# A change to a kernel

A Trainium2 kernel in raw Bass. Each change is traced through the code before it is run; then its result is given, and at the end why.

## The inputs

From the reference program:

~~~python
D_MODEL = 1024
BATCH = 1
SEQ = 256
DEPTH = 2
NORM_EPS = 1e-6
D_FF = 2816
FFN_RES_SCALE = 0.5
CONV_K = 4
SSD_HEADS = 16
SSD_HEAD_DIM = 64
SSD_WIDTH = SSD_HEADS * SSD_HEAD_DIM
SSD_GROUPS = 2
SSD_STATE = 128
SSD_CHUNK = 128
SSD_XBC = SSD_WIDTH + 2 * SSD_GROUPS * SSD_STATE
LRU_WIDTH = 1024
LRU_BLOCKS = 16
LRU_BLOCK_DIM = LRU_WIDTH // LRU_BLOCKS
LRU_C = 8.0
HYB_IN = SSD_WIDTH + SSD_XBC + SSD_HEADS + LRU_WIDTH + LRU_WIDTH
HYB_SPLITS = (SSD_WIDTH,
              SSD_WIDTH + SSD_XBC,
              SSD_WIDTH + SSD_XBC + SSD_HEADS,
              SSD_WIDTH + SSD_XBC + SSD_HEADS + LRU_WIDTH)
HYB_OUT = SSD_WIDTH + LRU_WIDTH
DIFF_HEADS = 8
DIFF_HEAD_DIM = 64
DIFF_WIDTH = DIFF_HEADS * 2 * DIFF_HEAD_DIM
Q_BLOCK = 128
ROPE_THETA = 500000.0
ROT_DIM = DIFF_HEAD_DIM // 4
N_EVEN = (DEPTH + 1) // 2
N_ODD = DEPTH // 2
kernel_name = "hybrid_ssd_rglru_diffattn_macaron"
~~~

The reference program's inputs, by name, type and shape:

~~~text
x: float32 [1, 256, 1024]
norm_ff1: float32 [2, 1024]
ffn1_gate: float32 [2, 1024, 2816]
ffn1_up: float32 [2, 1024, 2816]
ffn1_down: float32 [2, 2816, 1024]
norm_mix: float32 [2, 1024]
norm_ff2: float32 [2, 1024]
ffn2_gate: float32 [2, 1024, 2816]
ffn2_up: float32 [2, 1024, 2816]
ffn2_down: float32 [2, 2816, 1024]
hyb_w_in: float32 [1, 1024, 4624]
ssd_conv_w: float32 [1, 4, 1536]
ssd_conv_b: float32 [1, 1536]
ssd_dt_bias: float32 [1, 16]
ssd_a_log: float32 [1, 16]
ssd_d: float32 [1, 16]
ssd_norm: float32 [1, 1024]
lru_conv_w: float32 [1, 4, 1024]
lru_conv_b: float32 [1, 1024]
lru_w_ra: float32 [1, 16, 64, 64]
lru_b_ra: float32 [1, 1024]
lru_w_ix: float32 [1, 16, 64, 64]
lru_b_ix: float32 [1, 1024]
lru_lambda: float32 [1, 1024]
hyb_w_out: float32 [1, 2048, 1024]
dif_w_qkv: float32 [1, 1024, 3072]
dif_lq1: float32 [1, 64]
dif_lk1: float32 [1, 64]
dif_lq2: float32 [1, 64]
dif_lk2: float32 [1, 64]
dif_subln: float32 [1, 128]
dif_w_o: float32 [1, 1024, 1024]
final_norm: float32 [1024]
~~~

## The kernel

This version passes the check below. Parts that the changes do not touch are left out, as marked.

~~~python
import math
from contextlib import ExitStack
import numpy as np
import concourse.bass as bass
from concourse import mybir
P = 128
D, T, FF = 1024, 256, 2816
DT, FT = D // P, FF // P
TC = T // P
F32, F32R, BF16 = mybir.dt.float32, mybir.dt.float32r, mybir.dt.bfloat16
ALU, ACT, AX = mybir.AluOpType, mybir.ActivationFunctionType, mybir.AxisListType.X
EPS = 1e-6
# ... lines 13 to 19 left out
NX, NL = XBC // P, LW // P
# ... lines 21 to 30 left out
for _name, _n in (("norm_ff1", 16), ("norm_mix", 16), ("norm_ff2", 16), ("final_norm", 8), ("ssd_conv_w", 4 * NX),
                  ("ssd_conv_b", NX), ("lru_conv_w", 4 * NL), ("lru_conv_b", NL), ("lru_b_ra", NL), ("lru_b_ix", NL),
                  ("lru_lambda", NL), ("ssd_norm", 8), ("ssd_d", 8), ("dif_subln", 1)):
# ... lines 34 to 48 left out
def trunk(nc, a, out, phases=PHASES):
    ctx = ExitStack()
    with ctx:
# ... lines 52 to 72 left out
        psum = ctx.enter_context(nc.psum_tensor("psum", [P, 8, 512], F32))
        banks = [psum[:, i, :] for i in range(8)]
# ... lines 75 to 229 left out
        def begin_hi(act, p0, k, before, ring_full=True):
# ... lines 231 to 237 left out
        def read_out(eng, pair):
# ... lines 239 to 245 left out
            elif kind == "ffn":
                eng.wait_ge(s_gu, hidden_before(n) + j + 1)
            elif kind == "hyb":
                eng.wait_ge(s_pr, j + 1)
            elif j < AH:
# ... lines 251 to 414 left out
        def ffn_tensor(pe, n, i):
# ... lines 416 to 430 left out
            def first_pair():
                hi, lo = (part.rearrange("p s (k m) -> p s k m", k=DT) for part in (whi[:, 0:2, 0:SLOT_IN], wlo[:, 0:2, 0:SLOT_IN]))
                for i, (k0, k1) in enumerate(PARTS):
# ... lines 434 to 438 left out
                    elif i == 1:
# ... lines 440 to 473 left out
        def ffn_scalar(act, n, i, before):
# ... lines 475 to 519 left out
            for e in range(DT):
# ... lines 521 to 529 left out
                if n + 1 < len(phases) and phases[n + 1][0] == "hyb":
                    if e == 3:
                        lambda_exp_of_lru(act)
                    elif e == 4:
# ... lines 534 to 540 left out
        def ffn_vector(dve, n, i, before):
# ... lines 542 to 597 left out
            for e in range(DT):
# ... lines 599 to 607 left out
                if n + 1 < len(phases) and phases[n + 1][0] == "hyb":
                    if e == 2:
                        lambda_args(dve)
                    elif e == 4:
                        lambda_u(dve)
                    elif e == 5:
# ... lines 614 to 634 left out
        s_hw = sem("s_hw")
        s_zero = sem("s_zero")
        s_wdt = sem("s_wdt")
        s_wdh = sem("s_wdh")
        s_edge = sem("s_edge")
        s_sel = sem("s_sel")
        s_pr = sem("s_pr")
        s_cv = sem("s_cv")
        s_tap = sem("s_tap")
        s_xc = sem("s_xc")
        s_dtp = sem("s_dtp")
        s_lmx = sem("s_lmx")
        s_lme = sem("s_lme")
        s_lmu = sem("s_lmu")
        s_lml = sem("s_lml")
        s_lm = sem("s_lm")
        s_hrow = sem("s_hrow")
        s_hrp = sem("s_hrp")
        s_arow = sem("s_arow")
        s_dtx = sem("s_dtx")
        s_dtt = sem("s_dtt")
        s_spx = sem("s_spx")
        s_spe = sem("s_spe")
        s_spu = sem("s_spu")
        s_spl = sem("s_spl")
        s_sp = sem("s_sp")
        s_sums = sem("s_sums")
        s_cs = sem("s_cs")
        s_cbo = sem("s_cbo")
        s_tokp = sem("s_tokp")
        s_tok = sem("s_tok")
        s_cbp = sem("s_cbp")
        s_cb = sem("s_cb")
        s_xtp = sem("s_xtp")
        s_xt = sem("s_xt")
        s_seg = sem("s_seg")
        s_er = sem("s_er")
        s_csd = sem("s_csd")
        s_csb = [sem(f"s_csb{i}") for i in range(4)]
        s_dec = sem("s_dec")
        s_m = sem("s_m")
        s_y = sem("s_y")
        s_yr = sem("s_yr")
        s_sz = sem("s_sz")
        s_yg = sem("s_yg")
        s_ysq = sem("s_ysq")
        s_ysum = sem("s_ysum")
        s_yrms = sem("s_yrms")
        s_yrb = sem("s_yrb")
        s_yn = sem("s_yn")
        s_gp = sem("s_gp")
        s_gs = sem("s_gs")
        s_ix = sem("s_ix")
        s_at = sem("s_at")
        s_v = sem("s_v")
        s_u = sem("s_u")
        s_a2 = sem("s_a2")
        s_mu = sem("s_mu")
        s_hl = sem("s_hl")
        s_gl = sem("s_gl")
        s_yb = sem("s_yb")
        s_yhi = sem("s_yhi")
        s_ylo = sem("s_ylo")
        s_bhi = sem("s_bhi")
        s_blo = sem("s_blo")
        def grid(at, n, width=T):
            return arena[:, at:at + n * width].rearrange("p (n t) -> p n t", n=n)
        xbc = grid(0, NX)
        xtok = grid(3072, TC, LW)
        sz = grid(5120, NL)
        lrw = arena[:, 7168:9216].rearrange("p (t g m) -> p t g m", t=NL, g=2)
        lx_hi = grid(9216, 4)
        lr, li, la = (grid(10240, 4), grid(7168, 4)), (grid(11264, 4), grid(8192, 4)), (grid(12288, 4), xbc[:, 8:12, :])
        pad = arena[:, 13312:13312 + 4 * (T + 3)].rearrange("p (b m t) -> p b m t", b=2, m=2)
        cbm = grid(14348, 2, 3 * P)
# ... lines 710 to 715 stand in the diff
        dt_parts = arena[0:2 * HEADS, 3584:3584 + 2 * T].rearrange("p (g t) -> p g t", g=2)
        cs = arena[0:HEADS, 16012:16268]
        erows = hid[:, 8:12, :, :].rearrange("p a b t -> p (a b t)").bitcast(F32).rearrange("p (n t) -> p n t", n=HEADS)
        csb = hid[:, 0:8, :, :].rearrange("p a b t -> p (a b) t").bitcast(F32)
        dt_rows = arena[0:HEADS, 9216:9216 + T]
        head_diag = arena[0:HEADS, 9472:9472 + 2 * HEADS].rearrange("p (k h) -> p k h", k=2)
        a_row = arena[:, 9504:9504 + HEADS]
        X_, E_, U_, L_, D_, M_, DTA, DTN = (arena[:, 9536 + 32 * k:9568 + 32 * k] for k in range(8))
        head_rows = banks[6][:, 0:2 * HEADS]
        dt_tok = banks[5][:, 2 * HEADS:4 * HEADS]
        tok = small[:, 0:80]
        sum_tok = banks[5][:, 4 * HEADS:7 * HEADS]
        sum_rows = banks[3][0:HEADS, 0:T]
        lam8 = small[:, 80:88]
        lt = [small[:, 88 + 8 * k:96 + 8 * k] for k in range(6)]
        arms = small[:, 136:138]
# ... lines 732 to 742 stand in the diff
            return xbc[:, 8 + t, :] if t < 4 else lx_hi[:, t - 4, :]
        CONV = [8, 9, 10, 11, 0, 1, 2, 3, 4, 5, 6, 7]
        OUT_BLOCKS = [(d, q) for q in range(2) for d in range(DT)]
        def out_sum(d):
            return banks[(5, 7, 6, 4, 2, 3, 0, 1)[d]][:, 0:T]
        def column(name, c):
            return vec[:, VEC[name] + c:VEC[name] + c + 1]
        cb_ps = psum[:, 6:8, :]
        XT_BANK = (4, 2, 7, 7)
        GATE_BANK = (3, 4, 2, 5)
        def chain(eng, semaphore):
            done = [0]
            def link(ins):
                ins.then_inc(semaphore, 1)
                done[0] += 1
                eng.wait_ge(semaphore, done[0])
            return link
        def softplus_ratio(dve, link, u, d, m):
            link(dve.tensor_scalar(d, u, -1.0, None, ALU.add))
            link(dve.tensor_scalar(m, d, 0.0, None, ALU.is_equal))
            link(dve.tensor_tensor(d, d, m, ALU.add))
            link(dve.reciprocal(d, d))
        def softplus_end(dve, link, x, e, l, d, m, out_):
            link(dve.tensor_tensor(l, l, m, ALU.add))
            link(dve.tensor_tensor(e, e, d, ALU.mult))
            link(dve.tensor_tensor(l, l, e, ALU.mult))
            link(dve.scalar_tensor_tensor(out_, x, 0.0, l, ALU.max, ALU.add))
        def lambda_args(dve):
            dve.wait_ge(s_vec, 16)
            dve.tensor_scalar(lt[0], vec[:, VEC["lru_lambda"]:VEC["lru_lambda"] + NL], -1.0, None,
                              ALU.mult).then_inc(s_lmx, 1)
        def lambda_exp_of_lru(act):
            act.wait_ge(s_lmx, 1)
            act.activation(lt[1], lt[0], ACT.Abs).then_inc(s_lme, 1)
            act.wait_ge(s_lme, 1)
            act.activation(lt[1], lt[1], ACT.Exp, scale=-1.0).then_inc(s_lme, 1)
        def lambda_u(dve):
            dve.wait_ge(s_lme, 2)
            dve.tensor_scalar(lt[2], lt[1], 1.0, None, ALU.add).then_inc(s_lmu, 1)
        def lambda_ln_of_lru(act):
            act.wait_ge(s_lmu, 1)
            act.activation(lt[3], lt[2], ACT.Ln).then_inc(s_lml, 1)
        def lambda_value_of_lru(dve):
            link = chain(dve, s_lm)
            dve.wait_ge(s_lmu, 1)
            softplus_ratio(dve, link, lt[2], lt[4], lt[5])
            dve.wait_ge(s_lml, 1)
            softplus_end(dve, link, lt[0], lt[1], lt[3], lt[4], lt[5], lam8)
            link(dve.tensor_scalar(lam8, lam8, 8.0, None, ALU.mult))
            link(dve.tensor_scalar(nlam8, lam8, -1.0, None, ALU.mult))
        def conv_tile(ct):
            if ct < NX:
                return xbc[:, CONV[ct], :], "ssd_conv", NX, CONV[ct]
            return lx(ct - NX), "lru_conv", NL, ct - NX
        def hyb_weights(pool):
            pool.memset(arena[:, 7168:9216], 0.0).then_inc(s_zero, 1)
            pool.wait_ge(s_zero, 1)
            for g, name in enumerate(("lru_w_ra", "lru_w_ix")):
                w = a[name][0].rearrange("(t q) i j -> q i t j", q=2)
                for q in range(2):
                    pool.dma_start(lrw[64 * q:64 * q + 64, :, g, 64 * q:64 * q + 64], w[q]).then_inc(s_hw, 16)
            pool.dma_start(wdt, a["hyb_w_in"][0][:, COL_DT:COL_DT + HEADS].rearrange("(k p) m -> p k m", p=P)
                           ).then_inc(s_hw, 16)
        def hyb_sync(sp, n, i):
            b = 2 * first[n]
            w_in, w_out = a["hyb_w_in"][0], a["hyb_w_out"][0]
            cols = [COL_XBC + P * t for t in CONV] + [COL_XB + P * t for t in range(NL)]
            cols += [COL_Z + P * t for t in range(NL)] + [COL_GATE + P * t for t in range(NL)]
            for j, c in enumerate(cols):
                if j == 18:
                    sp.wait_ge(s_cs, 1)
                    sp.dma_start(cs_rows[:, 0:T], cs).then_inc(s_csd, 16)
                    sp.wait_ge(s_er, 1)
                    sp.dma_start(cs_rows[:, T:T + P], dt_rows[:, 0:P]).then_inc(s_csd, 16)
                    sp.wait_ge(s_csd, 32)
                if j in (18, 20, 22, 24):
                    q = (j - 18) // 2
                    rows = cs_rows[4 * q:4 * q + 4, 0:T].unsqueeze(0).to_broadcast([P, 4, T])
                    sp.dma_start(csb[:, 4 * q:4 * q + 4, :], rows).then_inc(s_csb[q], 16)
                    rows = cs_rows[4 * q:4 * q + 4, T:T + P].unsqueeze(0).to_broadcast([P, 4, P])
                    sp.dma_start(erows[:, 4 * q:4 * q + 4, :], rows).then_inc(s_csb[q], 16)
                load(sp, b, b % RING, w_in[:, c:c + P].rearrange("(k p) m -> p k m", p=P), DT)
                b += 1
            for d, q in OUT_BLOCKS:
                load(sp, b, b % RING, w_out[q * LW:(q + 1) * LW, d * P:(d + 1) * P]
                     .rearrange("(k p) m -> p k m", p=P), DT)
                b += 1
        def hyb_tensor(pe, n, i):
            p0 = first[n]
            def dt_product():
                pe.wait_ge(s_wdt, 1)
                for k in range(DT):
                    mm = pe.matmul(banks[3][0:2 * HEADS, :], wdt_parts[:, k, :], xn[:, k, :, :],
                                   start=k == 0, stop=k == DT - 1)
                mm.then_inc(s_dtp, 1)
            def rows_of_heads():
                pe.wait_ge(s_hrow, 1)
                pe.matmul(head_rows, ones[0:HEADS, :], head_diag.rearrange("p k h -> p (k h)"), start=True,
                          stop=True).then_inc(s_hrp, 1)
            def dt_to_tokens():
                pe.wait_ge(s_dtx, 1)
                pe.wait_ge(s_sel, 1)
                for c in range(TC):
                    for g in range(2):
                        mm = pe.matmul(dt_tok[:, c * HEADS:(c + 1) * HEADS], dt_parts[:, g, c * P:(c + 1) * P], part_sum,
                                       start=g == 0, stop=g == 1)
                mm.then_inc(s_dtt, 1)
            def sums_of_dt():
                pe.wait_ge(s_sp, 10)
                for c in range(TC):
                    pe.matmul(sum_rows[:, c * P:(c + 1) * P], DTA[:, c * HEADS:(c + 1) * HEADS], tri, start=True, stop=True)
                pe.matmul(sum_tok[:, 0:2 * HEADS], tri, DTA, start=True, stop=True)
                pe.matmul(sum_tok[:, 2 * HEADS:], tri, DTN[:, 0:HEADS], start=True, stop=False)
                pe.matmul(sum_tok[:, 2 * HEADS:], ones, DTA[:, 0:HEADS], start=False, stop=True).then_inc(s_sums, 1)
            def c_dot_b():
                pe.wait_ge(s_xc, 4)
                pe.wait_ge(s_rms, n + 1)
                for g in range(2):
                    bm, cm, out_ = xbc[:, 8 + g, :], xbc[:, 10 + g, :], cb_ps[:, g, :]
                    pe.matmul(out_[:, 0:T], bm[:, 0:P], cm, start=True, stop=True)
                    mm = pe.matmul(out_[:, T:T + P], bm[:, P:T], cm[:, P:T], start=True, stop=True)
                mm.then_inc(s_cbp, 1)
            def x_to_tokens(g):
                pe.wait_ge(s_xc, 6 + 2 * g)
                if g == 2:
                    pe.wait_ge(s_cb, 1)
                    pe.wait_ge(s_cbo, 1)
                elif g == 3:
                    pe.wait_ge(s_xt, 3)
                for c in range(TC):
                    for m in range(2):
                        mm = pe.transpose(banks[XT_BANK[g]][:, (2 * c + m) * P:(2 * c + m + 1) * P],
                                          xbc[:, 2 * g + m, c * P:(c + 1) * P], ident)
                mm.then_inc(s_xtp, 1)
            def head_y(hd):
# ... lines 878 to 888 stand in the diff
                          stop=True).then_inc(s_y, 1)
            def lru_gates(t):
                if t == 0:
                    pe.wait_ge(s_hw, 80)
                pe.wait_ge(s_tap, 3 * (NX + t - t % 2) + 5 + t % 2)
                if t == 0:
                    pe.wait_ge(s_cs, 1)
                    pe.wait_ge(s_xt, 1)
                elif t == 2:
                    pe.wait_ge(s_xt, 2)
                    pe.wait_ge(s_tok, 1)
                elif t >= 4:
                    pe.wait_ge(s_gs, 2 * (t - 3))
                o = banks[GATE_BANK[t % 4]]
                pe.matmul(o[:, 0:T], lrw[:, t, 0, :], lx(t), start=True, stop=True)
                pe.matmul(o[:, T:2 * T], lrw[:, t, 1, :], lx(t), start=True, stop=True).then_inc(s_gp, 1)
            def group_sums():
                pe.wait_ge(s_gs, 2 * NL)
                for t in range(NL):
                    g = t // 4
                    if t % 2 == 0:
                        pe.wait_ge(s_ysq, t // 2 + 1)
                    mm = pe.matmul(banks[3 + g][:, 0:T], ones, sz[:, t, :], start=t % 4 == 0, stop=t % 4 == 3)
                    if t % 4 == 3:
                        mm.then_inc(s_ysum, 1)
            after = {s: [] for s in range(18)}
            middle = {s: [] for s in range(18)}
            after[0] += [rows_of_heads]
            middle[1] += [dt_product]
            after[1] += [dt_to_tokens]
            middle[5] += [sums_of_dt]
# ... lines 920 to 927 stand in the diff
            for j in range(18):
                read_out(pe, p0 + j - 2)
                for m in range(2):
                    b = 2 * (p0 + j) + m
                    for part in early_tiles(n) if j + m == 0 else (None,):
                        multiply(pe, b, b % RING, DT, xn, 0, half(p0 + j, m),
                                 need=(lambda t: pe.wait_ge(s_xlo, DT * n + t + 1)) if j + m == 0 else None, part=part)
                    for task in middle[j] if m == 0 else ():
                        task()
                if j == 0:
                    token_sums(pe, n)
                for task in after[j]:
                    task()
            def ready(t):
                pe.wait_ge(s_ylo if t < 8 else s_blo, t % 8 + 1)
            def out_block(k, part=None):
                d, q = OUT_BLOCKS[k]
                if q == 0 and d in (6, 7):
                    read_out(pe, p0 + 10 + d)
                b = 2 * (p0 + 18) + k
                multiply(pe, b, b % RING, DT, hid, 8 * q, out_sum(d), start=q == 0, stop=q == 1,
                         need=ready if d == 0 else None, part=part)
            for part in (range(0, 4), range(4, 8)):
                for k in range(2):
                    out_block(k, part)
            for k in range(2, DT):
                out_block(k)
            for part in (range(0, 4), range(4, 6), range(6, 8)):
                for k in range(DT, DT + RING):
                    out_block(k, part)
            for k in range(DT + RING, 2 * DT):
                out_block(k)
        def hyb_scalar(act, n, i, before):
            p0 = first[n]
            def conv_first(j):
                act.wait_ge(s_pr, j + 1)
                for m in range(2):
                    o, name, _, c = conv_tile(2 * j + m)
                    k3 = (NX if name == "ssd_conv" else NL) * 3
                    act.activation(o, pad[:, j % 2, m, 3:3 + T], ACT.Identity, scale=column(name + "_w", k3 + c),
                                   bias=column(name + "_b", c)).then_inc(s_cv, 1)
            def conv_silu(j):
                for m in range(2):
                    act.wait_ge(s_tap, 6 * j + 5 + m)
                    o = conv_tile(2 * j + m)[0]
                    act.activation(o, o, ACT.Silu).then_inc(s_xc, 1)
            def softplus_exp():
                act.wait_ge(s_hrp, 1)
                act.activation(a_row, head_rows[:, HEADS:], ACT.Exp).then_inc(s_arow, 1)
                act.wait_ge(s_spx, 1)
                act.activation(E_, X_, ACT.Abs).then_inc(s_spe, 1)
                act.wait_ge(s_spe, 1)
                act.activation(E_, E_, ACT.Exp, scale=-1.0).then_inc(s_spe, 1)
            def softplus_ln():
                act.wait_ge(s_spu, 1)
                act.activation(L_, U_, ACT.Ln).then_inc(s_spl, 1)
            def take_sums():
                act.wait_ge(s_sums, 1)
                act.activation(cs, sum_rows, ACT.Copy).then_inc(s_cs, 1)
                act.activation(tok[:, 2 * HEADS:], sum_tok, ACT.Copy).then_inc(s_tok, 1)
            def factors():
                act.activation(dt_rows[:, 0:P], sum_rows[:, P:T], ACT.Exp).then_inc(s_er, 1)
                act.wait_ge(s_tok, 1)
                act.activation(tok[:, 64:80], tok[:, 64:80], ACT.Exp).then_inc(s_tok, 1)
            def take_cb_off():
                act.wait_ge(s_cbp, 1)
                act.activation(cbm[:, :, P:T], cb_ps[:, :, P:T], ACT.Copy).then_inc(s_cbo, 1)
# ... lines 995 to 1002 stand in the diff
                for q in range(2):
                    hd = 2 * m + q
                    for c in range(TC):
                        act.activation(v[:, q, 2 * P * c:2 * P * c + P], csb[:, hd, c * P:(c + 1) * P], ACT.Relu, scale=-1.0,
                                       bias=tok[:, 32 + 16 * c + hd:33 + 16 * c + hd]).then_inc(s_seg, 1)
                act.wait_ge(s_seg, 4 * m + 4)
                d = diagonal(v)
                act.activation(d, d, ACT.Exp, scale=-1.0).then_inc(s_dec, 1)
            def gates(t):
                act.wait_ge(s_gp, t + 1)
                o = banks[GATE_BANK[t % 4]]
                k = t // 4
                if t == 4:
                    act.wait_ge(s_gp, NL)
                act.activation(lr[k][:, t % 4, :], o[:, 0:T], ACT.Sigmoid, bias=column("lru_b_ra", t)).then_inc(s_gs, 1)
                act.activation(li[k][:, t % 4, :], o[:, T:2 * T], ACT.Sigmoid,
                               bias=column("lru_b_ix", t)).then_inc(s_gs, 1)
            def decay_of_lru(t):
                k = t // 4
                if t % 4 == 0:
# ... lines 1023 to 1028 stand in the diff
                act.wait_ge(s_at, 8 * k + 4)
                act.activation(lr[k][:, t % 4, :], lr[k][:, t % 4, :], ACT.Tanh, scale=lam8[:, t:t + 1]).then_inc(s_at, 1)
            def square_of_lru():
                act.wait_ge(s_ix, 2)
                act.wait_ge(s_at, 16)
                act.activation(lxb(1), la[1], ACT.Square).then_inc(s_a2, 1)
            def mult_of_lru(k):
                act.wait_ge(s_v, k + 2)
                act.activation(lr[k], lr[k], ACT.Sqrt, scale=SQRT_UP).then_inc(s_mu, 1)
            def silu_z(k):
                act.wait_ge(s_pr, 12 + 2 * k)
                v = sz[:, 4 * k:4 * k + 4, :]
                act.activation(v, v, ACT.Silu).then_inc(s_sz, 1)
            def gelu(k):
                act.wait_ge(s_pr, 15 + k)
                v = gate_of(k)
                act.activation(v, v, ACT.Gelu_apprx_tanh).then_inc(s_gl, 1)
            def square_y(k):
                act.wait_ge(s_yg, k + 1)
                act.activation(sz[:, 2 * k:2 * k + 2, :], xbc[:, 2 * k:2 * k + 2, :], ACT.Square).then_inc(s_ysq, 1)
            def lru_hi(k):
                act.wait_ge(s_yb, k + 1)
                for m in range(2):
                    act.activation(hid[:, 8 + 2 * k + m, 0, :], gate_of(k)[:, m, :], ACT.Copy).then_inc(s_bhi, 1)
            def group_rms(g):
                act.wait_ge(s_ysum, g + 1)
                act.activation(ygr[:, g, :], banks[3 + g][:, 0:T], ACT.Sqrt, scale=1.0 / 512,
                               bias=eps[:, 0:1]).then_inc(s_yrms, 1)
            def convert_hi_half(j, m):
                b = 2 * (p0 + j) + m
                split_hi(act, b, b % RING, DT, b // RING)
            def y_hi(t):
                act.wait_ge(s_yn, t + 1)
                act.activation(hid[:, t, 0, :], xbc[:, t, :], ACT.Copy).then_inc(s_yhi, 1)
            todo = {s: [] for s in range(26)}
            todo[4] += [softplus_ln]
            for j in range(10):
                todo[j + 2] += [lambda j=j: conv_first(j)]
            todo[3] += [softplus_exp]
            todo[7] += [take_cb_off]
            for j in range(6):
                todo[max(j + 3, 4)] += [lambda j=j: conv_silu(j)]
            todo[6] += [take_sums]
            todo[6] += [factors]
            for m in range(8):
                todo[8 + m] += [lambda m=m: decay(m)]
            todo[12] += [lambda t=t: gates(t) for t in range(4)]
            todo[13] += [lambda t=t: decay_of_lru(t) for t in range(4)] + [lambda t=t: tanh_of_lru(t) for t in range(4)]
            todo[14] += [lambda t=t: gates(t) for t in range(4, 8)]
            todo[15] += [lambda: convert_hi_half(16, 0), lambda: silu_z(0), lambda: silu_z(1), lambda: convert_hi_half(16, 1)]
            todo[16] += [lambda: square_y(0), lambda: square_y(1), lambda: square_y(2)]
            todo[16] += [lambda: convert_hi_half(17, 0), lambda: square_y(3), lambda: convert_hi_half(17, 1)]
            todo[17] += [lambda: group_rms(0), lambda: group_rms(1)] + [lambda t=t: y_hi(t) for t in range(4)]
            todo[17] += [lambda: convert_hi_half(18, 0), lambda: convert_hi_half(18, 1), lambda: mult_of_lru(0)]
            todo[18] += [lambda t=t: y_hi(t) for t in range(4, NL)]
            todo[19] += [lambda t=t: decay_of_lru(t) for t in range(4, 8)]
            todo[19] += [lambda: convert_hi_half(20, 0), lambda: convert_hi_half(20, 1)]
            todo[19] += [lambda t=t: tanh_of_lru(t) for t in range(4, 8)] + [square_of_lru]
            todo[20] += [lambda: mult_of_lru(1)]
            todo[21] += [lambda k=k: gelu(k) for k in range(4)]
            todo[21] += [lambda: convert_hi_half(22, 0), lambda: lru_hi(0), lambda: lru_hi(1)]
            todo[22] += [lambda: convert_hi_half(22, 1), lambda: convert_hi_half(23, 0), lambda: convert_hi_half(23, 1)]
            todo[23] += [lambda: lru_hi(2), lambda: lru_hi(3)]
            begin_hi(act, p0, DT, before)
            for s in range(24):
                if s == 1:
                    token_rms(act, n)
                if s >= 2 and s not in (16, 17, 18, 20, 22, 23):
                    convert_hi(act, p0 + s, DT)
                for task in todo[s]:
                    task()
            def left(d):
                def work(split):
                    split()
                    residual_hi(act, n + 1, d)
# ... lines 1104 to 1113 left out
        def hyb_vector(dve, n, i, before):
# ... lines 1115 to 1119 left out
            def conv_taps(j):
                for k in (2, 1, 0):
                    for m in range(2):
# ... lines 1123 to 1125 left out
                        if k == 2:
                            dve.wait_ge(s_cv, 2 * j + m + 1)
                        else:
                            dve.wait_ge(s_tap, 6 * j + 2 * (2 - k) + m - 1)
                        dve.scalar_tensor_tensor(o, pad[:, j % 2, m, k:k + T], column(name + "_w", k * step + c), o,
                                                 ALU.mult, ALU.add).then_inc(s_tap, 1)
            def conv_edges():
                dve.memset(pad[:, :, :, 0:3], 0.0).then_inc(s_edge, 1)
            def dt_weights():
                dve.wait_ge(s_hw, 80)
                dve.wait_ge(s_blk, 2 * p0)
                top, rest = (wdt_parts[:, :, HEADS * g:HEADS * g + HEADS] for g in range(2))
                dve.tensor_copy(top, wdt).then_inc(s_wdh, 1)
                dve.wait_ge(s_wdh, 1)
                dve.tensor_tensor(rest, wdt, top.bitcast(F32), ALU.subtract).then_inc(s_wdt, 1)
            def diagonals_of_heads():
                dve.wait_ge(s_const, 32)
                dve.tensor_tensor(head_diag, ident[0:HEADS, 0:HEADS].unsqueeze(1).to_broadcast([HEADS, 2, HEADS]),
                                  heads[:, 0:2].unsqueeze(2).to_broadcast([HEADS, 2, HEADS]), ALU.mult).then_inc(s_hrow, 1)
                dve.tensor_tensor(part_sum, ident[0:2 * HEADS, 0:HEADS], ident[0:2 * HEADS, HEADS:2 * HEADS],
                                  ALU.add).then_inc(s_sel, 1)
            def scaled_dt():
                dve.wait_ge(s_dtp, 1)
                dve.tensor_tensor(dt_parts, banks[3][0:2 * HEADS, :].rearrange("p (g t) -> p g t", g=2),
                                  rb[0:2 * HEADS, :].unsqueeze(1).to_broadcast([2 * HEADS, 2, T]),
                                  ALU.mult).then_inc(s_dtx, 1)
            def by_head(v):
                return v.rearrange("p (c h) -> p c h", c=TC)
            def softplus_args():
                dve.wait_ge(s_dtt, 1)
                dve.wait_ge(s_arow, 1)
                dve.tensor_copy(D_[:, 0:HEADS], head_rows[:, 0:HEADS]).then_inc(s_hrow, 1)
                dve.wait_ge(s_hrow, 2)
                dve.tensor_tensor(by_head(X_), by_head(dt_tok), D_[:, 0:HEADS].unsqueeze(1).to_broadcast([P, TC, HEADS]),
                                  ALU.add).then_inc(s_spx, 1)
            def softplus_u():
                dve.wait_ge(s_spe, 2)
                dve.tensor_scalar(U_, E_, 1.0, None, ALU.add).then_inc(s_spu, 1)
                dve.wait_ge(s_spu, 1)
            def steps_of_dt():
                softplus_ratio(dve, link, U_, D_, M_)
                dve.wait_ge(s_spl, 1)
                softplus_end(dve, link, X_, E_, L_, D_, M_, tok[:, 0:2 * HEADS])
                link(dve.tensor_tensor(by_head(DTN), by_head(tok[:, 0:2 * HEADS]),
                                       a_row.unsqueeze(1).to_broadcast([P, TC, HEADS]), ALU.mult))
                dve.tensor_scalar(DTA, DTN, -1.0, None, ALU.mult).then_inc(s_sp, 1)
            def take_cb():
                dve.wait_ge(s_cbp, 1)
                dve.wait_ge(s_cbo, 1)
                blocks = cb_ps[:, :, 0:3 * P].rearrange("p g (c t) -> p g c t", c=3)[:, :, 0:3:2, :]
                dst = cbm.rearrange("p g (c t) -> p g c t", c=3)[:, :, 0:3:2, :]
                dve.tensor_tensor(dst, blocks, tri.unsqueeze(1).unsqueeze(1).to_broadcast([P, 2, 2, P]),
                                  ALU.mult).then_inc(s_cb, 1)
            def take_x(g):
                dve.wait_ge(s_xtp, g + 1)
                src = banks[XT_BANK[g]][:, :].rearrange("p (c q e) -> p c q e", c=TC, q=4)
                dts = tok[:, 0:32].rearrange("p (c q) -> p c q", c=TC)[:, :, 4 * g:4 * g + 4]
                dst = xtok[:, :, 4 * g * HD:(4 * g + 4) * HD].rearrange("p c (q e) -> p c q e", q=4)
                dve.tensor_tensor(dst, src, dts.unsqueeze(3).to_broadcast([P, TC, 4, HD]), ALU.mult).then_inc(s_xt, 1)
            def decay_products(m):
                dve.wait_ge(s_dec, m + 1)
                if m == 0:
                    dve.wait_ge(s_cb, 1)
                    dve.wait_ge(s_cbo, 1)
                    dve.wait_ge(s_tok, 2)
                dve.wait_ge(s_csb[m // 2], 32)
                v, c = seg_pair(m), cbm[:, m // 4, :]
                d = diagonal(v)
                both_ = c.rearrange("p (c t) -> p c t", c=3)[:, 0:3:2, :].unsqueeze(1).to_broadcast([P, 2, 2, P])
                dve.tensor_tensor(d, d, both_, ALU.mult).then_inc(s_m, 1)
                for q in range(2):
                    hd = 2 * m + q
                    dve.scalar_tensor_tensor(v[:, q, P:T], erows[:, hd, :], tok[:, 64 + hd:65 + hd], c[:, P:T], ALU.mult,
                                             ALU.mult).then_inc(s_m, 1)
            def convert_lo_half(j, m):
                b = 2 * (p0 + j) + m
# ... lines 1202 to 1208 stand in the diff
                dve.tensor_tensor(li[k], li[k], lxb(k), ALU.mult).then_inc(s_ix, 1)
            def gate_y(k):
                dve.wait_ge(s_sz, k // 2 + 1)
                dve.wait_ge(s_yr, 2 * k + 2)
                y = xbc[:, 2 * k:2 * k + 2, :]
                dve.tensor_tensor(y, y, sz[:, 2 * k:2 * k + 2, :], ALU.mult).then_inc(s_yg, 1)
            def lru_mult2(k):
                dve.wait_ge(s_at, 8 * k + 8)
                dve.wait_ge(s_ix, k + 1)
                t = lxb(k)
                if k == 0:
                    dve.tensor_tensor(t, la[k], la[k], ALU.mult).then_inc(s_v, 1)
                    dve.wait_ge(s_v, 1)
                else:
                    dve.wait_ge(s_a2, 1)
                dve.scalar_tensor_tensor(lr[k], t, 1.0, lr[k], ALU.add, ALU.mult).then_inc(s_v, 1)
            def lru_in(k):
                dve.wait_ge(s_mu, k + 1)
                dve.scalar_tensor_tensor(li[k], lr[k], SQRT_UP ** -0.5, li[k], ALU.mult, ALU.mult).then_inc(s_u, 1)
            def lru_scan(tiles):
                k = tiles[0] // 4
                dve.wait_ge(s_u, k + 1)
                for t in tiles:
                    dve.tensor_tensor_scan(lr[k][:, t % 4, :], la[k][:, t % 4, :], li[k][:, t % 4, :], 0.0, ALU.mult,
                                           ALU.add).then_inc(s_hl, 1)
            def gate_scaled(k):
                scaled(14 + k, gate_of(k))
            def lru_out(k):
                dve.wait_ge(s_gl, k + 1)
                dve.wait_ge(s_hl, 2 * k + 2)
                v = gate_of(k)
                dve.tensor_tensor(v, v, lr[k // 2][:, 2 * (k % 2):2 * (k % 2) + 2, :], ALU.mult).then_inc(s_yb, 1)
            def lru_lo(k):
                dve.wait_ge(s_yb, k + 1)
                for m in range(2):
                    dve.wait_ge(s_bhi, 2 * k + m + 1)
                    t = 8 + 2 * k + m
                    dve.tensor_tensor(hid[:, t, 1, :], gate_of(k)[:, m, :], hid[:, t, 0, :].bitcast(F32),
                                      ALU.subtract).then_inc(s_blo, 1)
            def y_rrms(g):
                dve.wait_ge(s_yrms, g + 1)
                reciprocal_of_rows(dve, ygr[:, g, :], ygr[:, g, :], sz[:, 2 + g, :], tok[:, 8 * g:8 * g + 8], s_yrb)
            def y_norm(t):
                if t % 4 == 0:
                    dve.wait_ge(s_yrb, t // 4 + 1)
                dve.wait_ge(s_yg, t // 2 + 1)
                dve.scalar_tensor_tensor(xbc[:, t, :], xbc[:, t, :], column("ssd_norm", t), ygr[:, t // 4, :], ALU.mult,
                                         ALU.mult).then_inc(s_yn, 1)
            def y_lo(t):
                dve.wait_ge(s_yn, t + 1)
                dve.wait_ge(s_yhi, t + 1)
                dve.tensor_tensor(hid[:, t, 1, :], xbc[:, t, :], hid[:, t, 0, :].bitcast(F32),
                                  ALU.subtract).then_inc(s_ylo, 1)
            todo = {s: [] for s in range(26)}
            first_work = {s: [] for s in range(26)}
            first_work[3] += [softplus_args]
            todo[4] += [steps_of_dt]
            todo[7] += [take_cb]
            todo[8] += [lambda: take_x(0)]
            todo[9] += [lambda: take_x(1)]
            for j in range(10):
                todo[j + 2] += [lambda j=j: conv_taps(j)]
            todo[2] += [scaled_dt]
            todo[3] += [softplus_u]
# ... lines 1273 to 1279 stand in the diff
            todo[14] += [lambda: lru_mult2(0)]
            todo[15] += [lambda: lru_ix(1)]
            first_work[16] += [lambda: convert_lo_half(16, 0)] + [lambda k=k: gate_y(k) for k in range(3)]
            first_work[16] += [lambda: convert_lo_half(16, 1)]
            first_work[17] += [lambda: gate_y(3)]
            first_work[18] += [lambda: y_rrms(0), lambda: y_norm(0)]
            for t in range(1, 4):
                first_work[18] += [lambda t=t: y_norm(t), lambda t=t: y_lo(t - 1)]
            first_work[18] += [lambda: y_lo(3), lambda: y_rrms(1)]
            todo[18] += [lambda: y_norm(4)]
            for t in range(5, NL):
                todo[18] += [lambda t=t: y_norm(t), lambda t=t: y_lo(t - 1)]
            todo[18] += [lambda: y_lo(NL - 1)]
            first_work[19] += [lambda: lru_in(0)]
            todo[19] += [lambda: lru_scan(range(0, 4))]
            todo[20] += [lambda: lru_mult2(1), lambda: lru_in(1)]
            todo[21] += [lambda: lru_scan(range(4, 6)), lambda: lru_out(0), lambda: lru_out(1)]
            todo[21] += [lambda: convert_lo_half(22, 0), lambda: lru_lo(0), lambda: lru_lo(1)]
            todo[21] += [lambda: convert_lo_half(22, 1), lambda: convert_lo_half(23, 0), lambda: lru_out(2)]
            todo[22] += [lambda: convert_lo_half(23, 1), lambda: lru_lo(2)]
            todo[22] += [lambda: lru_scan(range(6, 8)), lambda: lru_out(3), lambda: lru_lo(3)]
            def read_pair(j):
                if j < 10:
                    scaled(j, pad[:, j % 2, :, 3:3 + T])
                elif j < 14:
                    scaled(j, sz[:, 2 * (j - 10):2 * (j - 10) + 2, :])
                else:
                    gate_scaled(j - 14)
            conv_edges()
            diagonals_of_heads()
            begin_lo(dve, p0, DT, before)
            dt_weights()
            for s in range(1, 24):
                if s == 1:
                    token_scale(dve, n)
                    continue
                if s < 20:
                    read_pair(s - 2)
                for task in first_work[s]:
                    task()
                if s not in (16, 22, 23):
                    convert_lo(dve, p0 + s, DT)
                for task in todo[s]:
                    task()
            def left(d):
                def work(split):
                    dve.wait_ge(s_blk, 2 * (p0 + 18) + OUT_BLOCKS.index((d, 1)) + 1)
                    add_residual(dve, n, d, out_sum(d), 1.0)
                    split()
                    residual_lo(dve, n + 1, d)
                return work
            def last(split):
                for d in (DT - 2, DT - 1):
                    dve.wait_ge(s_blk, 2 * (p0 + 18) + OUT_BLOCKS.index((d, 1)) + 1)
                    add_residual(dve, n, d, out_sum(d), 1.0)
                for d in (DT - 2, DT - 1):
                    residual_lo(dve, n + 1, d)
                split()
            for d in range(4):
                b = 2 * (p0 + 24) + d
                left(d)(lambda: split_lo(dve, b, b % RING, DT))
            return [left(4), left(5), last, plain]
        def lxb(k):
            return xbc[:, 8:12, :] if k == 0 else lx_hi[:, :, :]
        s_lamin = sem("s_lamin")
        s_lam = sem("s_lam")
        s_lamp = sem("s_lamp")
        s_lame = sem("s_lame")
        s_mask = sem("s_mask")
        s_t1 = sem("s_t1")
        s_qraw = sem("s_qraw")
        s_rbt = sem("s_rbt")
        s_rtok = sem("s_rtok")
        s_rope = sem("s_rope")
        s_qt = [sem(f"s_qt{i}") for i in range(2)]
# ... lines 1355 to 1438 left out
        def att_tensor(pe, n, i):
# ... lines 1440 to 1466 left out
            def outputs(i):
# ... lines 1468 to 1471 left out
                elif i < 3:
# ... lines 1473 to 1492 left out
            after = {s: [] for s in range(12)}
            after[1] += [lambda_sums]
            after[3] += [scale_to_tokens]
            for t in range(AH - 1):
                after[t + 4] += [lambda t=t: weights_turned(t)]
            for t in range(AH):
                after[t + 2] += [lambda t=t: scores(t)]
            for j in range(AH):
# ... lines 1501 to 1508 left out
                for task in after[j]:
# ... lines 1510 to 1531 left out
            for task in after[8]:
# ... lines 1533 to 1535 left out
            for task in after[9]:
# ... lines 1537 to 1540 left out
            for task in after[10]:
# ... lines 1542 to 1548 left out
            def out_block(k, part=None):
                b = 2 * (p0 + 12) + k
                if part is None or part[0] == 0:
                    if k == 2:
                        pe.wait_ge(s_olo, 2)
                    elif k == 3:
# ... lines 1555 to 1667 left out
        def att_vector(dve, n, i, before):
# ... lines 1669 to 1698 left out
            def masked_scores(t):
# ... lines 1700 to 1702 left out
                elif t >= 2:
# ... lines 1704 to 1859 left out
def tables():
# ... lines 1861 to 1867 left out
    hd, rot = 64, 16
# ... lines 1869 to 1872 left out
    for c in range(P // hd):
        for r in range(half):
            lo, hi = c * hd + r, c * hd + half + r
# ... lines 1876 to 1881 left out
def kernel(**inputs):
# ... lines 1883 to 1890 left out
    rows += [_np.repeat(x["ssd_d"].reshape(-1), HD).reshape(-1, P), x["dif_subln"].reshape(-1, P)]
    arrays = {
        "xT": _np.ascontiguousarray(x["x"][0].T),
        "vec": _np.ascontiguousarray(_np.concatenate(rows, axis=0).T),
        "heads": _np.ascontiguousarray(_np.stack([x[k][0] for k in ("ssd_dt_bias", "ssd_a_log", "ssd_d")], axis=1)),
# ... lines 1896 to 1907 left out
~~~

## The check

Each version is built for the chip and then run in the instruction-level simulator with its race detector on. The run must end, and the outputs must be finite and agree with the reference within bounds. A version can fail by a data race, a semaphore race, a deadlock, NaN or inf, wrong values, a read of memory that it has not written, or a refusal by the build. The simulator fills memory that was never written with NaN and refuses most reads of bytes that still belong to an earlier tile.

## Change 1, to the kernel above

~~~diff
--- before.py
+++ after.py
@@ -710,6 +710,7 @@
         seg = grid(15116, 2, 3 * P)
         seg_z = grid(6400, 2, 3 * P)
         seg_p = grid(13312, 2, 3 * P)
+        seg_a = grid(12288, 2, 3 * P)
         wdt = arena[:, 15884:16012].rearrange("p (k m) -> p k m", k=DT)
         wdt_parts = hid[:, 12, 0, :].rearrange("p (k m) -> p k m", k=DT)
         part_sum = arena[0:2 * HEADS, 3328:3328 + HEADS]
@@ -732,11 +733,13 @@
         ygr = sz[:, 0:2, :]
         ident, tri = cst("ident"), cst("tri")
         def seg_pair(m):
-            return seg if m % 2 == 0 else seg_z if m < 4 else seg_p
+            return (seg, seg_z, seg_a, seg_z, seg, seg_p, seg, seg_p)[m]
         def diagonal(v):
             return v.rearrange("p q (c t) -> p q c t", c=3)[:, :, 0:3:2, :]
         def seg_of(hd):
             return seg_pair(hd // 2)[:, hd % 2, :]
+        def y_bank(t):
+            return banks[6][:, (t % 2) * T:(t % 2 + 1) * T]
         def gate_of(k):
             return xtok[:, k % 2, 512 * (k // 2):512 * (k // 2) + 512].rearrange("p (m t) -> p m t", m=2)
         def lx(t):
@@ -878,11 +881,11 @@
                 t, q = hd // 2, hd % 2
                 pe.wait_ge(s_m, 3 * t + 3)
                 pe.wait_ge(s_xt, t // 2 + 1)
-                if t and q == 0:
+                if hd == 0:
+                    pe.wait_ge(s_cbo, 1)
+                elif hd % 4 == 0:
                     pe.wait_ge(s_yr, t)
-                elif t == 0:
-                    pe.wait_ge(s_cbo, 1)
-                o = banks[6][64 * q:64 * q + 64, :]
+                o = y_bank(t)[64 * q:64 * q + 64, :]
                 v = seg_of(hd)
                 pe.matmul(o[:, 0:T], xtok[:, 0, HD * hd:HD * hd + HD], v[:, 0:T], start=True, stop=False)
                 pe.matmul(o[:, P:T], xtok[:, 1, HD * hd:HD * hd + HD], v[:, T:3 * P], start=False,
@@ -920,8 +923,8 @@
             after[5] += [c_dot_b]
             for g, s in enumerate((6, 7, 10, 12)):
                 after[s] += [lambda g=g: x_to_tokens(g)]
-            for m in range(8):
-                after[8 + m] += [lambda m=m: head_y(2 * m), lambda m=m: head_y(2 * m + 1)]
+            for k in range(4):
+                after[9 + 2 * k] += [lambda hd=hd: head_y(hd) for hd in range(4 * k, 4 * k + 4)]
             for k, s in enumerate((9, 10, 12, 13)):
                 after[s] += [lambda k=k: lru_gates(2 * k), lambda k=k: lru_gates(2 * k + 1)]
             after[16] += [group_sums]
@@ -995,8 +998,8 @@
             def decay(m):
                 act.wait_ge(s_csb[m // 2], 32)
                 act.wait_ge(s_tok, 1)
-                if m >= 2:
-                    act.wait_ge(s_y, 2 * m - 2)
+                if m in (3, 4, 6, 7):
+                    act.wait_ge(s_y, {3: 4, 4: 2, 6: 10, 7: 12}[m])
                 if m == 5:
                     act.wait_ge(s_tap, 3 * (NX + NL))
                 v = seg_pair(m)
@@ -1023,6 +1026,8 @@
                     act.wait_ge(s_gs, 8 * k + 8)
                     if k == 1:
                         act.wait_ge(s_v, 2)
+                    else:
+                        act.wait_ge(s_y, 6)
                 act.activation(la[k][:, t % 4, :], lr[k][:, t % 4, :], ACT.Exp, scale=nlam8[:, t:t + 1]).then_inc(s_at, 1)
             def tanh_of_lru(t):
                 k = t // 4
@@ -1202,7 +1207,7 @@
                 split_lo(dve, b, b % RING, DT)
             def take_y(t):
                 dve.wait_ge(s_y, 2 * t + 2)
-                dve.scalar_tensor_tensor(xbc[:, t, :], xbc[:, t, :], column("ssd_d", t), banks[6][:, 0:T], ALU.mult,
+                dve.scalar_tensor_tensor(xbc[:, t, :], xbc[:, t, :], column("ssd_d", t), y_bank(t), ALU.mult,
                                          ALU.add).then_inc(s_yr, 1)
             def lru_ix(k):
                 dve.wait_ge(s_gs, 8 * k + 8)
@@ -1273,7 +1278,7 @@
             for m in range(8):
                 first_work[9 + m] += [lambda m=m: decay_products(m)]
             for m in range(8):
-                first_work[10 + m] += [lambda m=m: take_y(m)]
+                first_work[11 + m - m % 2] += [lambda m=m: take_y(m)]
             first_work[12] += [lambda: take_x(2)]
             first_work[14] += [lambda: take_x(3)]
             todo[13] += [lambda: lru_ix(0)]
~~~

### Trace

1. The diff, hunk by hunk.
- Hunk 1 adds `seg_a = grid(12288, 2, 3 * P)`, arena floats 12288 to 13056.
- Hunk 2 reassigns the seg buffers of pairs m=0..7 to seg, seg_z, seg_a, seg_z, seg, seg_p, seg, seg_p. It also adds `y_bank(t)`, the low or high 256 columns of `banks[6]`.
- Hunk 3 makes `head_y` wait on s_cbo at hd 0 and on `s_yr >= t` only at hd 4, 8 and 12. Output goes to `y_bank(t)`.
- Hunk 4 runs four heads each in after[9], [11], [13] and [15].
- Hunk 5 changes the s_y waits of `decay`.
- Hunk 6 adds `s_y >= 6` before the first `la[0]` write.
- Hunk 7 makes `take_y` read `y_bank(t)`.
- Hunk 8 schedules take_y(0,1) at 11, (2,3) at 13, (4,5) at 15 and (6,7) at 17.

2. Does seg_a overlap something live? `la[0]` is `grid(12288, 4)`, 12288 to 13312, so seg_a lies inside it. `li[0]` ends at 12288 and `pad` starts at 13312. ScalarE writes `la[0]` in todo[13], after `act.wait_ge(s_y, 6)`. Heads 4 and 5 are the readers of seg_a, and they are the fifth and sixth s_y increments. VectorE's writes into seg_a precede those heads through `pe.wait_ge(s_m, 3 * t + 3)`, 9 for t=2. The bytes are first written by `decay(2)` and `decay_products(2)`, which between them cover columns 0:P, T:3P and P:T of each head. Every column is written before the matmuls read it. The overlap is closed by the s_y wait.

3. Are the seg reuses guarded?
- m=3 reuses seg_z after m=1 (heads 2, 3): wait 4.
- m=4 reuses seg after m=0 (heads 0, 1): wait 2.
- m=6 reuses seg after m=4 (heads 8, 9): wait 10.
- m=7 reuses seg_p after m=5 (heads 10, 11): wait 12.
- m=5 is the first use of seg_p and waits `s_tap` at `3 * (NX + NL)`, the last tap on `pad`.

All five counts match the head order on TensorE.

4. Is seg_z (6400 to 7168, sz tiles 5 to 7) overwritten too early? `read_pair(12)` writes sz tiles 4 and 5. It drains pair 12, which TensorE issues after after[11], the step that holds heads 6 and 7. The Trainium skill's TensorE page states that matmuls start and end in program order, so the pair's completion covers those heads. The body of `scaled` is left out, but the pair must be complete before it can be drained. The gate pairs overwrite xtok: pair 14 goes over heads 0 to 7 and pair 16 over heads 8 to 15. Both are drained after the last head that reads them.

5. Can the four-head batches deadlock? In after[9], heads 2 and 3 need `s_m >= 6`, from `decay_products(1)` in VectorE's first_work[10]. Before it VectorE needs `read_pair(8)`, and pair 8 is already issued. ScalarE's `decay(1)` in todo[9] needs only s_csb and s_tok. In after[11], head 4 waits s_yr 2. take_y(0) and take_y(1) stand in first_work[11] after `decay_products(2)`, and they need s_y 2 and 4 from after[9]. Head 6 needs `decay_products(3)` in first_work[12], whose `decay(3)` waits only for s_y 4. Last trip: head 12 waits s_yr 6, supplied at VectorE step 15 after s_y reaches 12 in after[13]. Heads 14 and 15 need `decay_products(7)` at step 16, whose `decay(7)` waits for s_y 12. `gate_y(2)` needs s_yr 6, already reached at step 15; `gate_y(3)` is appended behind take_y(7). No cycle shows in the printed lines.

6. Is bank 6 shared safely inside one batch? `y_bank(0)` is `banks[6][:, 0:256]` and `y_bank(1)` is `banks[6][:, 256:512]`, different columns of one bank. Heads q=0 and q=1 write partitions 0:64 and 64:128, so each half reaches all four quadrants. The old code made head 2 wait `s_yr >= 1`, so VectorE's read of t=0 ended before TensorE wrote t=1. The new `elif hd % 4 == 0` leaves hd 2 and 3 without that wait. Meanwhile take_y(0) still has `dve.wait_ge(s_y, 2 * t + 2)`, that is s_y >= 2, which heads 0 and 1 satisfy.

7. Does anything else order take_y(0) after heads 2 and 3? VectorE after `decay_products(1)` runs convert_lo(10) and conv_taps(8), then read_pair(9). Pair 9 is issued before after[9], so draining it says nothing about heads 2 and 3. Next comes `decay_products(2)`, waiting for `s_dec >= 3`. ScalarE's `decay(2)` has no s_y wait, since 2 is not in `(3, 4, 6, 7)`. Its neighbour conv_first(8) waits only for s_pr 9. take_y(0) then reads bank 6 once s_y is 2. Heads 2 and 3 need only s_m 6 and s_xt 1, and may still be writing the bank. Neither direction is ordered.

8. Do disjoint columns excuse it? The Trainium skill's PSUM page says a TensorE write and a VectorE read in the same bank and quadrant collide even at disjoint columns. The kernel respects this elsewhere. `softplus_args` waits s_arow before reading its half of head_rows, and `take_cb` waits s_cbo although ScalarE reads other columns. Here no such wait exists.

9. Do the other batches differ? At k=2, take_y(4) waits s_y 10. `decay_products(6)` before it gets only s_y 10 through `decay(6)`, so heads 10 and 11 stay unordered with the read. At k=3, take_y(6) waits s_y 14 while heads 14 and 15 may write. At k=1, take_y(2) waits s_y 6 against heads 6 and 7. `decay(4)` adds only s_y 2. The hole recurs in every batch.

10. Are the accumulation flags a separate fault? Head 2's `start=True` clears the bits of bank 6 in its quadrants, but heads 0 and 1 have finished both of their matmuls by then and their data remain. The values stay right, so wrong sums are not the first failure.

11. Forecast: buffers, counts and schedule close. The unordered VectorE read of one half of bank 6 against TensorE's write of the other half does not, and a race detector that treats PSUM by bank should report it.

Verdict before the run: it fails with a data race (chance of passing: 14 in 100).

### Result

The version failed with a data race.

~~~text
PsumBankConflict: PSUM bank conflict (core 0): DVE READ(psum) and the earlier PE WRITE(psum) both use PSUM bank 6, partitions 0-31, and nothing orders them: the earlier instruction is PE instruction #1592 and engine DVE is only synchronized with PE instructions through #1590.
Prior Instruction I-1681 :  PE Matmult out=[dt.float32@psum_set+3456:[[4096, 64], [1, 128]]] in=[dt.float32@arena_set+6656:[[16272, 128], [1, 128]], dt.float32@arena_set+4224:[[16272, 128], [1, 64]]] start_tensor_calc=False stop_tensor_calc=True tile_size=(128, 64) tile_position=(0, 0)  update:S[s_y]++1
Current Instruction I-7606 : DVE TensorScalarPtr wait:S[s_y]>=2 out=[dt.float32@arena_set:[[16272, 128], [1, 256]]] in=[dt.float32@arena_set:[[16272, 128], [1, 256]], dt.float32@vec_set+188:[[197, 128], [1, 1]], dt.float32@psum_set+3072:[[4096, 128], [1, 256]]] op0=AluOpType.mult reverse0=False op1=AluOpType.add reverse1=False apply_transpose=False is_tensor_scalar_addr=False is_scalar_tensor_tensor=True is_tensor_tensor_scan=False negate_second_output=False  update:S[s_yr]++1
~~~

## Trying a fix

Steps 6 to 9 found this. The DVE read is take_y(0) with `S[s_y]>=2`, bank 6 at psum+3072; the PE write at psum+3456 is head 2's second matmul into `y_bank(1)`. Each even take_y must wait for its whole batch, `s_y` at 4, 8, 12 or 16.

~~~diff
--- before.py
+++ after.py
@@ -1207,5 +1207,5 @@
                 split_lo(dve, b, b % RING, DT)
             def take_y(t):
-                dve.wait_ge(s_y, 2 * t + 2)
+                dve.wait_ge(s_y, 4 * (t // 2) + 4)
                 dve.scalar_tensor_tensor(xbc[:, t, :], xbc[:, t, :], column("ssd_d", t), y_bank(t), ALU.mult,
                                          ALU.add).then_inc(s_yr, 1)
~~~

All four heads now finish before either half of bank 6 is read, and heads 4, 8 and 12 still wait for both reads through `s_yr`. The batch's last `decay_products` stands one VectorE step before the reads, so the longer wait should close no cycle; odd take_y calls keep their old counts. The remaining risk is a second fault hidden behind this one, such as an earlier user of `seg_a` in the left-out lines. Chance of passing: 88 in 100.

The patched version passed the check.

The pass confirms that the batch-wide wait orders the reads after the writes in the simulator; the patched version was not run on a chip. The patch cures the fault with one line and undoes no part of the change. The "must" before the patch is too strong: a TensorE wait that holds the second pair's heads until the even `take_y` has read, as the original had, would order the accesses too, but it would take back the batching. It gives up the overlap of each even `take_y` with the next pair's two heads. Bank 6 is read by the same line in every batch, so the printed code shows no other place to mend.

## Why change 1 failed

The rule that decides the case is the one on the Trainium skill's PSUM page: accesses by two engines to one bank and quadrant must be ordered, even at disjoint columns. In the original kernel `if t and q == 0` with `pe.wait_ge(s_yr, t)` held head 2 until `take_y(0)` had finished. On a chip an overlap would raise `PSUM_COLLISION`, with wrong data likely in the reader (not run).

The trace in hindsight. The forecast was right and so was the cause. Steps 6 to 8 decided it.

Step 5 leaves out waits twice. It says `decay(1)` "needs only s_csb and s_tok", but it also waits `act.wait_ge(s_seg, 4 * m + 4)`, that is 8, met by its own four activations after four from `decay(0)`. It also says that `decay(3)` "waits only for s_y 4", but `decay(3)` waits for `s_csb[1]`, `s_tok` and `s_seg` 16 as well. The deadlock conclusion stands. Step 3's "All five counts match the head order on TensorE" fits only the four `s_y` counts; the fifth, `3 * (NX + NL)` on `s_tap`, counts VectorE's taps.

Step 4 rested partly on the left-out body of `scaled`. The pass of the patched version settles the reuse and deadlock doubts of steps 2 to 5 for the simulator. The later batches of step 9 were not shown to fail by a run of their own: the message stops at the first pair. The patched version closes them too, since its waits there are 8, 12 and 16.

To carry over. When a change packs two results into separate columns of one PSUM bank and batches their matmuls, check that every matmul of the batch that touches that bank and quadrant is ordered against the read, and not only those that made the columns it reads. Either the reader's wait covers the matmul, or the matmul waits for the read. The same holds for any two engines on one bank and quadrant.
